# A change to a kernel

A Trainium2 kernel in Tile. Each change is traced through the code before it is run; then its result is given, and at the end why.

## The inputs

From the reference program:

~~~python
D_MODEL = 2048
BATCH = 1
SEQ = 256
DEPTH = 1
GRID_W = 64
HEAD_DIM = 128
N_HEADS = D_MODEL // HEAD_DIM
N_HEADS_NA = N_HEADS // 4
N_HEADS_DIL = N_HEADS - N_HEADS_NA
W_NA = N_HEADS_NA * HEAD_DIM
W_DIL = N_HEADS_DIL * HEAD_DIM
NA_ROWS = 8
NA_COLS = 16
NA_QCOLS = 16
NA_KCOLS = NA_QCOLS + NA_COLS
DIL_PAIRS = ((128, 1), (512, 4), (2048, 16))
D_FF = 5632
PLE_DIM = 256
ROPE_THETA = 10000.0
EPS = 1e-6
NEG = -1e30
kernel_name = "hymba_style_na_dilated_macaron_encoder"
_drawn_inputs = setup_inputs
def setup_inputs(seed: int = 0) -> dict:
    key = jax.random.key(seed)
    ks = jax.random.split(key, 24)
    D = D_MODEL
    f32 = jnp.float32
    def nrm(k, shape, scale):
        return jax.random.normal(k, shape, f32) * scale
    def gain(k):
        return 1.0 + 0.05 * jax.random.normal(k, (DEPTH, D), f32)
    return {
        "x": nrm(ks[0], (BATCH, SEQ, D), 1.0),
        "p": nrm(ks[1], (DEPTH, BATCH, SEQ, PLE_DIM), 1.0),
        "ffn1_pre_g": gain(ks[2]),
        "ffn1_w_gate": nrm(ks[3], (DEPTH, D, D_FF), D ** -0.5),
        "ffn1_w_up": nrm(ks[4], (DEPTH, D, D_FF), D ** -0.5),
        "ffn1_w_down": nrm(ks[5], (DEPTH, D_FF, D), D_FF ** -0.5),
        "ffn1_post_g": gain(ks[6]),
        "mix_pre_g": gain(ks[7]),
        "w_qkv": nrm(ks[8], (DEPTH, D, 3 * D), D ** -0.5),
        "na_rpb": nrm(ks[9], (DEPTH, N_HEADS_NA, 2 * NA_ROWS - 1, 2 * NA_COLS - 1), 0.1),
        "out_g": gain(ks[10]),
        "w_o": nrm(ks[11], (DEPTH, D, D), D ** -0.5),
        "mix_post_g": gain(ks[12]),
        "ffn2_pre_g": gain(ks[13]),
        "ffn2_w_gate": nrm(ks[14], (DEPTH, D, D_FF), D ** -0.5),
        "ffn2_w_up": nrm(ks[15], (DEPTH, D, D_FF), D ** -0.5),
        "ffn2_w_down": nrm(ks[16], (DEPTH, D_FF, D), D_FF ** -0.5),
        "ffn2_post_g": gain(ks[17]),
        "ple_pre_g": gain(ks[18]),
        "w_ple_gate": nrm(ks[19], (DEPTH, D, D), D ** -0.5),
        "w_ple_proj": nrm(ks[20], (DEPTH, PLE_DIM, D), PLE_DIM ** -0.5),
        "ple_post_g": gain(ks[21]),
    }
def setup_inputs(seed=0):
    import zlib
    import numpy as np
    out = dict(_drawn_inputs(seed))
    spreads = {}
    factors = {'ffn2_pre_g': 2.84, 'ffn2_post_g': 4.12, 'ple_pre_g': 18.896, 'ple_post_g': 3.03}
    for name, (base, spread) in spreads.items():
        noise = np.random.default_rng([zlib.crc32(name.encode()), seed]).standard_normal(out[name].shape)
        drawn = base * np.exp(spread * noise) if base else spread * noise
        out[name] = __import__('jax').numpy.asarray(drawn.astype(out[name].dtype))
    for name, factor in factors.items():
        out[name] = (out[name] * factor).astype(out[name].dtype)
    return out
~~~

## The kernel

This version passes the check below.

~~~python
from contextlib import ExitStack
import concourse.bass as bass
import concourse.tile as tile
from concourse import mybir
from concourse.masks import make_identity
from concourse._compat import with_exitstack
F32 = mybir.dt.float32
F32R = mybir.dt.float32r
AF = mybir.ActivationFunctionType
ALU = mybir.AluOpType
AX = mybir.AxisListType
PSUM = bass.MemoryType.PSUM
P = 128
D = 2048
S = 256
NT = S // P
DFF = 5632
PLE = 256
HD = 128
GW = 64
NB = 512
KB = NB // P
EPS = 1e-6
SUPER = 8
MID = 3
ROWS = (0, 1, 2, 3, 8, 9, 10, 11), (4, 5, 6, 7, 12, 13, 14, 15)
RQ = len(ROWS[0])
BIG = 3.0e38
@with_exitstack
def encoder_layer(ctx: ExitStack, tc: tile.TileContext, a: dict, out: bass.AP):
    nc = tc.nc
    const = ctx.enter_context(tc.tile_pool(name="const", bufs=1))
    resid = ctx.enter_context(tc.tile_pool(name="resid", bufs=1))
    acts = ctx.enter_context(tc.tile_pool(name="acts", bufs=1))
    wpool = ctx.enter_context(tc.tile_pool(name="wpool", bufs=3))
    work = ctx.enter_context(tc.tile_pool(name="work", bufs=2))
    small = ctx.enter_context(tc.tile_pool(name="small", bufs=4))
    ps_acc = ctx.enter_context(tc.tile_pool(name="ps_acc", bufs=4, space=PSUM))
    ps_tr = ctx.enter_context(tc.tile_pool(name="ps_tr", bufs=2, space=PSUM))
    ps_o = ctx.enter_context(tc.tile_pool(name="ps_o", bufs=2, space=PSUM))
    small.tile([P, 16], F32, name="align", bufs=1)
    ident = const.tile([P, P], F32, name="ident")
    make_identity(nc, ident)
    mhalf = const.tile([P, 16], F32, name="mhalf")
    nc.gpsimd.memset(mhalf, -0.5)
    unread = const.tile([P, NB], mybir.dt.bfloat16, name="unread")
    nc.scalar.activation(mhalf[:, 15:], mhalf[:, :1], AF.Copy, scale=mhalf[:, :1])
    def new_raw(name="raw"):
        return wpool.tile([P, 2, NB], F32, name=name, tag="raw", bufs=4)
    def load_rows(w, r0, n, c0):
        raw = new_raw()
        rows_ = w[r0 : r0 + n * P, c0 : c0 + NB]
        raw_loads.append(nc.sync.dma_start(raw[:, :n], rows_.rearrange("(k p) n -> p k n", p=P)))
        return raw
    def split(raw):
        n, m = raw.shape[1:]
        wh = wpool.tile([P, 2, NB], F32R, name="wh", bufs=6)[:, :, :m]
        wl = wpool.tile([P, 2, NB], F32R, name="wl", bufs=6)[:, :, :m]
        splits[:] = [
            nc.scalar.copy(wh[:, :n], raw),
            nc.vector.tensor_tensor(wl[:, :n], raw, wh[:, :n].bitcast(F32), op=ALU.subtract),
        ]
        return [(wh[:, i], wl[:, i]) for i in range(n)]
    def load_parts(w, r0, nk, c0):
        parts = []
        for k0 in range(0, nk, 2):
            n = min(2, nk - k0)
            parts += split(load_rows(w, r0 + k0 * P, n, c0)[:, :n])
        return parts
    def mac(acc, xs, parts, first=False, last=False, low_last=False):
        if low_last:
            for i, ((xh, xl), (wh, wl)) in enumerate(zip(xs, parts)):
                nc.tensor.matmul(acc, xh, wh, start=first and i == 0, stop=False)
                nc.tensor.matmul(acc, xh, wl, start=False, stop=False)
            for i, ((xh, xl), (wh, wl)) in enumerate(zip(xs, parts)):
                nc.tensor.matmul(acc, xl, wh, start=False, stop=last and i == len(parts) - 1)
            return
        for i, ((xh, xl), (wh, wl)) in enumerate(zip(xs, parts)):
            lead, tail = first and i == 0, last and i == len(parts) - 1
            nc.tensor.matmul(acc, xh, wh, start=lead, stop=False, skip_group_check=True)
            nc.tensor.matmul(acc, xl, wh, start=False, stop=False, skip_group_check=True)
            nc.tensor.matmul(acc, xh, wl, start=False, stop=tail, skip_group_check=True)
    def of_tile(lhs, t):
        tok = slice(t * P, (t + 1) * P)
        return [(hi[:, tok], lo[:, tok]) for hi, lo in lhs]
    later, raw_loads, splits, ffn_pool, sums_pool = [], [], [], [None], [None]
    block_order = []
    def block_tile(i, shape, name, dtype=F32):
        return ffn_pool[0].tile(shape, dtype, name=name, tag=f"raw_b{block_order[i]}", bufs=1)
    def product(
        acc, lhs, w, r0, c0, first=True, last=True, steps=None, ahead=None, mid=None, jobs=True, low_last=False
    ):
        nk = len(lhs)
        s0 = 0
        for n in steps or [nk % SUPER] * (nk % SUPER > 0) + [SUPER] * (nk // SUPER):
            if ahead is not None:
                ahead(s0)
            parts = load_parts(w, r0 + s0 * P, n, c0)
            for t in range(NT):
                xs = of_tile(lhs[s0 : s0 + n], t)
                lead, tail = first and s0 == 0, last and s0 + n == nk
                cut = n - MID if mid is not None and t == NT - 1 and s0 + n == nk else 0
                if cut > 0:
                    mac(acc[t], xs[:cut], parts[:cut], first=lead)
                    lead = False
                if mid is not None and t == NT - 1 and s0 + n == nk:
                    mid()
                cut = max(cut, 0)
                mac(acc[t], xs[cut:], parts[cut:], first=lead, last=tail, low_last=low_last)
            s0 += n
            if jobs:
                run_later()
    def halves(lhs, a_, b_):
        n = len(lhs) // 2
        for r0 in range(0, n, KB):
            both = [(acc, load_parts(w, r0 * P, KB, c0)) for acc, w, c0 in (a_, b_)]
            for t in range(NT):
                xs = of_tile(lhs[r0 : r0 + KB], t)
                for acc, parts in both:
                    mac(acc[t], xs, parts, first=r0 == 0, low_last=True)
        run_later()
        for acc, w, c0 in (a_, b_):
            product(acc, lhs[n:], w, n * P, c0, first=False, steps=[KB, KB], low_last=True)
    def run_later():
        for job in later:
            job()
        later.clear()
    def pair_product(lhs, sums, wa, ca, wb, cb, fill, apart):
        def bank(name):
            return ps_acc.tile([P, NB], F32, name=f"pair_{name}", tag="acc")
        rq = RQ - 2 * apart
        rows1, rows2 = ([lhs[k] for k in ks[:rq]] for ks in ROWS)
        a11, a12, a22 = of_tile(rows1, 0), of_tile(rows2, 0), of_tile(rows2, 1)
        s1, s2, s3, s4 = (x[:rq] for x in sums)
        def spans(step):
            for k0, k1 in ((0, KB), (KB, rq)):
                for k in range(k0, k1, step):
                    yield k, min(k + step, k1)
        def weight_rows(w, j, c, k0, k1):
            r0 = ROWS[j][k0] * P
            return w[r0 : r0 + (k1 - k0) * P, c : c + NB].rearrange("(k p) n -> p k n", p=P)
        def blocks(w, j, c, i):
            raw = block_tile(i, [P, RQ, NB], "raw_b")
            for k0, k1 in spans(KB):
                raw_loads.append(nc.sync.dma_start(raw[:, k0:k1], weight_rows(w, j, c, k0, k1)))
            return raw
        def add_rows(raw, w, j, c):
            for k0, k1 in spans(2):
                nc.gpsimd.dma_start(raw[:, k0:k1], weight_rows(w, j, c, k0, k1), accum_op=ALU.add)
        def split_rows(raw):
            return sum((split(raw[:, k : min(k + 2, rq)]) for k in range(0, rq, 2)), [])
        def add(x, y):
            n = 2 if apart else 4
            for k in range(0, rq, n):
                j = slice(k, min(k + n, rq))
                nc.vector.tensor_tensor(x[:, j], x[:, j], y[:, j], op=ALU.add)
        def combine(out_, x, y, op):
            nc.vector.tensor_tensor(out_, x, y, op=op)
        def copied(name, x):
            t = ffn_pool[0].tile([P, NB], F32, name=name, tag="part", bufs=3)
            nc.scalar.copy(t, x)
            return t
        def rest(w, c, accs_, i, first=False):
            ks = [x[i] for x in ROWS]
            raw = new_raw()
            rows_ = w[:, c : c + NB].rearrange("(k p) n -> p k n", p=P)
            raw_loads.append(nc.sync.dma_start(raw, rows_[:, ks[0] : ks[1] + 1 : ks[1] - ks[0]]))
            parts = split(raw)
            for t, acc in accs_:
                mac(acc, of_tile([lhs[k] for k in ks], t), parts, first=first)
        if apart:
            g0, g1, u0, u1 = (bank(x) for x in ("g0", "g1", "u0", "u1"))
            rest(wb, cb, [(1, u1), (0, u0)], RQ - 1, first=True)
            run_later()
            ra1, rb2 = blocks(wa, 0, ca, 0), blocks(wb, 1, cb, 1)
            mac(g1, a11, split_rows(ra1), first=True)
            p1 = copied("p1", g1)
            add_rows(ra1, wb, 0, cb)
            mac(u0, s4, split_rows(rb2))
            rest(wb, cb, [(1, u1), (0, u0)], RQ - 2)
            fill()
            mac(g0, s1, split_rows(ra1), first=True)
            p5 = copied("p5", g0)
            add(ra1, rb2)
            add_rows(rb2, wb, 0, cb)
            fill()
            ra2 = blocks(wa, 1, ca, 2)
        else:
            ra1 = blocks(wa, 0, ca, 0)
            g0, g1 = bank("g0"), bank("g1")
            mac(g0, a11, split_rows(ra1), first=True)
            nc.scalar.copy(g1, g0)
            add_rows(ra1, wb, 0, cb)
            run_later()
            ra2 = blocks(wa, 1, ca, 1)
            fill()
            mac(g0, a12, split_rows(ra2))
            rb2 = blocks(wb, 1, cb, 2)
            u0, u1 = bank("u0"), bank("u1")
            mac(u0, s1, split_rows(ra1), first=True)
            nc.scalar.copy(u1, u0)
            add(ra1, rb2)
            fill()
            mac(u0, s4, split_rows(rb2))
            add_rows(rb2, wb, 0, cb)
            fill()
        mac(g1, s2, split_rows(ra1))
        t4 = ra1 if apart else ra2
        add(t4, ra2 if apart else ra1)
        u0_ = copied("u0_s", g1)
        if apart:
            combine(u0_, u0_, p5, ALU.subtract)
        combine(u0_, u0, u0_, ALU.subtract)
        fill()
        mac(g1, s3, split_rows(rb2))
        if apart:
            u1_ = p5
            combine(u1_, u1_, g1, ALU.subtract)
            combine(u1_, u1, u1_, ALU.add)
            mac(g0, a12, split_rows(ra2), first=True)
        else:
            u1_ = copied("u1_s", g1)
            combine(u1_, u1, u1_, ALU.subtract)
        mac(g1, a22, split_rows(t4))
        if apart:
            rest(wa, ca, [(0, g0), (1, g1)], RQ - 2)
            rest(wa, ca, [(0, g0), (1, g1)], RQ - 1)
            combine(p1, g0, p1, ALU.add)
            g0 = p1
            fill()
        block_order[:] = [block_order[i] for i in ((1, 2, 0) if apart else (0, 2, 1))]
        return (g0, g1), (u0_, u1_)
    def accs(name):
        return [ps_acc.tile([P, NB], F32, name=f"{name}{t}", tag="acc") for t in range(NT)]
    def gain(pool, g, c0, name, tag, bufs):
        t = pool.tile([P, NB], F32, name=name, tag=tag, bufs=bufs)
        nc.sync.dma_start(t, bass.AP(tensor=g.tensor, offset=g.offset + c0, ap=[[0, P], [1, NB]]))
        return t
    def rsqrt_mean(v, n, scale):
        m = small.tile([P, 1], F32, name="m")
        r = small.tile([P, 1], F32, name="r", bufs=12)
        c = scale * scale
        nc.vector.tensor_reduce(m, v, axis=AX.X, op=ALU.add)
        nc.vector.tensor_scalar(m, m, c / n, c * EPS, op0=ALU.mult, op1=ALU.add)
        nc.gpsimd.tensor_tensor(r, m, mhalf[:, :1], op=ALU.pow)
        return r
    def squares(x, acc_col):
        nc.scalar.activation(unread, x, AF.Square, accum_out=acc_col)
    def transposed_split(x, hi, lo, t, g=None, pool=work, tag="sq", bufs=2):
        tr = ps_tr.tile([P, KB, P], F32, name="tr", tag="tr")
        for k in range(KB):
            nc.tensor.transpose(tr[:, k], x[:, k * P : (k + 1) * P], ident)
        tok = slice(t * P, (t + 1) * P)
        if g is not None:
            y = pool.tile([P, KB, P], F32, name="y_g", tag=tag, bufs=bufs)
            nc.vector.tensor_tensor(y, tr, g.unsqueeze(2).broadcast_to([P, KB, P]), op=ALU.mult)
            tr = y
        nc.scalar.copy(hi[:, :, tok], tr)
        nc.vector.tensor_tensor(lo[:, :, tok], tr, hi[:, :, tok].bitcast(F32), op=ALU.subtract)
        return tr
    def token_sums(*parts):
        n_all = sum(p_[0].shape[1] for p_ in parts)
        hi = resid.tile([P, 2, 2, n_all, P], F32R, name="sums_h", tag="h")
        lo = sums_pool[0].tile([P, 2, 2, n_all, P], F32R, name="sums_l", tag="sums_l", bufs=1)
        k0 = 0
        for a11, a12, a21, a22 in parts:
            n = a11.shape[1]
            y = [work.tile([P, 2, 2, P], F32, name="y_s", tag="sq")[:, :, :n] for _ in range(2)]
            nc.vector.tensor_tensor(y[0][:, 0], a21, a22, op=ALU.subtract)
            nc.vector.tensor_tensor(y[0][:, 1], y[0][:, 0], a11, op=ALU.subtract)
            nc.vector.tensor_tensor(y[1][:, 0], a11, a21, op=ALU.subtract)
            nc.vector.tensor_tensor(y[1][:, 1], a12, y[0][:, 1], op=ALU.add)
            for i in range(2):
                hi_, lo_ = (x[:, i, :, k0 : k0 + n] for x in (hi, lo))
                nc.scalar.copy(hi_, y[i])
                nc.vector.tensor_tensor(lo_, y[i], hi_.bitcast(F32), op=ALU.subtract)
            k0 += n
        return [
            [(hi[:, i, j, k], lo[:, i, j, k]) for k in range(n_all)]
            for i in range(2)
            for j in range(2)
        ]
    def new_split(pool, name, bufs):
        hi = pool.tile([P, KB, S], F32R, name=f"{name}_h", tag=f"{name}_h", bufs=bufs)
        lo = pool.tile([P, KB, S], F32R, name=f"{name}_l", tag=f"{name}_l", bufs=bufs)
        return hi, lo
    def rows(blocks):
        return [(hi[:, k], lo[:, k]) for hi, lo in blocks for k in range(KB)]
    dram = ctx.enter_context(tc.tile_pool(name="dram", bufs=1, space=bass.MemoryType.DRAM))
    h_kept = dram.tile([P, NT, D], F32, name="h_kept")
    stream = [None]
    def load_stream(src):
        h = stream[0] = resid.tile([P, NT, D], F32, name="h", tag="h")
        for t in range(NT):
            nc.sync.dma_start(h[:, t], src(t))
    row_g = const.tile([P, 5, D // P], F32, name="row_g")
    nc.sync.dma_start(row_g, a["row_gT"].rearrange("p (i k) -> p i k", i=5))
    xT = a["xT"].rearrange("(k p) s -> p k s", p=P)
    x_blocks = [new_split(acts, "u", D // NB) for _ in range(D // NB)]
    x_first, x_kept = [], []
    def load_x(k):
        if k % 2:
            return
        hi, lo = (u[:, k % KB : k % KB + 2] for u in x_blocks[k // KB])
        if k == 0:
            x_kept.append(block_tile(2, [P, RQ, 2, S], "xb"))
        xb = x_kept[0][:, k // 2]
        nc.sync.dma_start(xb, xT[:, k : k + 2])
        for i in range(2):
            g = row_g[:, 0, k + i : k + i + 1]
            nc.scalar.activation(hi[:, i], xb[:, i], AF.Copy, scale=g)
            nc.vector.scalar_tensor_tensor(
                lo[:, i], xb[:, i], g, hi[:, i].bitcast(F32), op0=ALU.mult, op1=ALU.subtract
            )
        x_first.append(xb)
    def load_h(k):
        t = k // KB - 1
        if not 0 <= t < NT:
            return
        xr = [new_raw() for _ in range(2)]
        with tc.issue_after(raw_loads[-1].ins):
            for i in range(2):
                rows_ = a["x"][t * P : (t + 1) * P, i * 2 * NB : (i + 1) * 2 * NB]
                nc.sync.dma_start(xr[i], rows_.rearrange("p (b n) -> p b n", n=NB))
        x_factors.append(prenorm_factor([xr[b // 2][:, b % 2] for b in range(D // NB)]))
    x_factors = []
    def prenorm_factor(x):
        ss = small.tile([P, D // NB], F32, name="ssh")
        for b in range(D // NB):
            squares(x[b], ss[:, b : b + 1])
        return rsqrt_mean(ss, D, 1.0)
    last_f = {}
    def residual(fg, ssf, scale, blocks, rs, g, sums=None, y_pool=None):
        blocks += [new_split(acts, "u", D // NB) for _ in range(D // NB)]
        r, y0 = [], []
        h = stream[0]
        for b0 in range(0, D // NB, 2):
            for t in range(NT):
                if b0 == 0:
                    r.append(rsqrt_mean(ssf[t], D, scale))
                for b in range(b0, b0 + 2):
                    cols = slice(b * NB, (b + 1) * NB)
                    fg_t = last_f.pop(t) if b == D // NB - 1 and t in last_f else fg[:, t, cols]
                    nc.vector.scalar_tensor_tensor(
                        h[:, t, cols], fg_t, r[t], h[:, t, cols], op0=ALU.mult, op1=ALU.add
                    )
                    y = transposed_split(
                        h[:, t, cols], *blocks[b], t, g[:, b * KB : (b + 1) * KB],
                        **(dict(pool=y_pool, tag="y0", bufs=8) if y_pool is not None else {}),
                    )
                    y0.append(y)
                if sums is not None and b0:
                    nc.gpsimd.dma_start(h_kept[:, t], h[:, t])
                yield
        later.append(
            lambda: rs.extend(
                prenorm_factor([h[:, t, b * NB : (b + 1) * NB] for b in range(D // NB)]) for t in range(NT)
            )
        )
        if sums is not None:
            later.append(
                lambda: sums.extend(
                    token_sums(
                        *([y[:, i : i + 2] for y in y0[j : j + 4]] for j in (0, 4) for i in (0, 2)),
                    )
                )
            )
    def square_sums():
        return [small.tile([P, D // NB], F32, name="ssf") for _ in range(NT)]
    def swiglu(pool, f, ssf, res, blocks, rs, sums, w_gate, w_up, w_down, g_post, src):
        lhs = rows(blocks)
        ffn_pool[0] = pool
        block_order[:] = 1, 2, 0
        def gated(x, t):
            y = work.tile([P, NB], F32, name="gs", tag="sq")
            nc.scalar.activation(y, x, AF.Silu, scale=rs[t])
            return y
        def open_down(b, pool_=ps_o, tag="o"):
            acc = open_[b] = [pool_.tile([P, NB], F32, name=f"down{t}", tag=tag) for t in range(NT)]
            if b in begun:
                for t in range(NT):
                    nc.scalar.copy(acc[t], f[:, t, b * NB : (b + 1) * NB])
        def scaled_out(b, t, acc, gp):
            f_t = f[:, t, b * NB : (b + 1) * NB]
            squares(acc, ssf[t][:, b : b + 1])
            if b == D // NB - 1:
                f_t = last_f[t] = pool.tile([P, NB], F32, name="fg", tag="part", bufs=3)
            nc.vector.tensor_tensor(f_t, acc, gp, op=ALU.mult)
        def down(nb, b, hid, first=True, last=True, **bank):
            if first:
                open_down(b, **bank)
            acc = open_[b]
            first = first and b not in begun
            parts = load_parts(w_down, nb * NB, KB, b * NB)
            for t in range(NT):
                mac(acc[t], of_tile(rows([hid]), t), parts, first=first, last=last)
                if last:
                    nc.scalar.copy(f[:, t, b * NB : (b + 1) * NB], acc[t])
            if last:
                begun.add(b)
        nbs, waiting, open_, left, begun = DFF // NB, [], {}, {}, set()
        def downs(nb, b, hid):
            steps = [] if b not in left else [lambda x=left.pop(b): down(x[0], b, x[1], last=False)]
            return steps + [lambda first=not steps: down(nb, b, hid, first=first)]
        def fill():
            if waiting and (job := waiting.pop(0)) is not None:
                job()
        for nb in range(nbs):
            c0 = nb * NB
            if True:
                if nb > 0:
                    gate, up = pair_product(lhs, sums, w_gate, c0, w_up, c0, fill, nb == 1)
                    if nb == nbs - 1:
                        load_stream(src)
                    gs = [gated(gate[t], t) for t in range(NT)]
                else:
                    gate, up = accs("gate"), accs("up")
                    if rs is None:
                        steps = [1, 1, 2, 4, 4, 4]
                        def ahead_gate(k):
                            for j in range(k, k + (4 if k >= KB else 1)):
                                load_x(j)
                        def ahead_up(k):
                            load_h(k)
                            if k == KB:
                                with tc.issue_after(splits[0].ins), tc.issue_after(splits[1].ins):
                                    for i, x in enumerate(x_first):
                                        g = row_g[:, 0, 2 * i : 2 * i + 2].unsqueeze(2).broadcast_to([P, 2, S])
                                        nc.vector.tensor_tensor(x, x, g, op=ALU.mult)
                                    half = [slice(t * P, (t + 1) * P) for t in range(NT)]
                                    xk = x_kept[0].rearrange("p i j s -> p (i j) s")
                                    sums[:] = token_sums(
                                        *(
                                            [xk[:, r0 : r0 + n, h_] for h_ in half for r0 in (i, j)]
                                            for i, j, n in ((0, 4, 2), (2, 6, 2), (8, 12, 2), (10, 14, 2))
                                        )
                                    )
                        product(gate, lhs, w_gate, 0, c0, steps=steps, ahead=ahead_gate)
                        product(up, lhs, w_up, 0, c0, steps=[4] * 4, ahead=ahead_up)
                        rs = x_factors
                        gs = [gated(gate[t], t) for t in range(NT)]
                    else:
                        halves(lhs, (gate, w_gate, c0), (up, w_up, c0))
                        gs = [gated(gate[t], t) for t in range(NT)]
                if nb < nbs - 1:
                    hid = new_split(pool, "hid", 2)
                else:
                    both = block_tile(0, [P, 2, KB, S], "hid_2", F32R)
                    hid = both[:, 0], both[:, 1]
                for t in range(NT):
                    y = up[t] if nb > 0 else pool.tile([P, NB], F32, name="hm", tag="part", bufs=3)
                    nc.vector.scalar_tensor_tensor(y, up[t], rs[t], gs[t], op0=ALU.mult, op1=ALU.mult)
                    later.append(lambda y=y, s_=hid, t=t: transposed_split(y, *s_, t))
            if nb < nbs - 1:
                now = (0, 1, 2) if nb == 0 else (3, 2) if nb % 2 else (0, 1)
                waiting = sum((downs(nb, b, hid) for b in now), [])
                if nb == 1: waiting.insert(1, None)
                left.update({b: (nb, hid) for b in range(D // NB) if b not in now})
        for b in (0, 1):
            down(left[b][0], b, left[b][1], last=False, **(dict(pool_=ps_acc, tag="acc") if b else {}))
            if b == 0:
                run_later()
        hrows = rows([hid])
        gains = block_tile(1, [P, D // NB, NB], "gains")
        nc.sync.dma_start(gains, bass.AP(tensor=g_post.tensor, offset=g_post.offset, ap=[[0, P], [NB, D // NB], [1, NB]]))
        for cols in ((0,), (1, 2, 3)):
            blocks_ = []
            for b in cols:
                gp = gains[:, b]
                if b > 1:
                    open_down(b, **(dict(pool_=ps_acc, tag="acc") if b == 2 else {}))
                blocks_.append((b, gp, open_[b], load_parts(w_down, nb * NB, KB, b * NB)))
            for t in range(NT):
                for b, gp, acc, parts in blocks_:
                    mac(acc[t], of_tile(hrows, t), parts, last=True)
                    scaled_out(b, t, acc[t], gp)
    def embedding_rows():
        p_raw = new_raw("p_raw")
        nc.sync.dma_start(p_raw[:, :, :S], a["pT"].rearrange("(k p) s -> p k s", p=P))
        return split(p_raw[:, :, :S])
    p_kept = dram.tile([P, NT * 2, NB], F32, name="p_kept")
    with tc.tile_pool(name="ffn1", bufs=2) as pool:
        f = pool.tile([P, NT, D], F32, name="f", bufs=1)
        sums_pool[0] = pool
        ssf, u_blocks, u_rs = square_sums(), [], []
        res = residual(f, ssf, 2.0, u_blocks, u_rs, row_g[:, 1])
        swiglu(
            pool, f, ssf, res, x_blocks, None, [],
            a["ffn1_w_gate"], a["ffn1_w_up"], a["ffn1_w_down"], a["ffn1_post_g"],
            lambda t: a["x"][t * P : (t + 1) * P],
        )
        p_rows, p_out = embedding_rows(), block_tile(2, [P, 2 * NT, NB], "pp_s")
        for b in range(2):
            acc = [ps_acc.tile([P, NB], F32, name=f"pp{t}", tag="acc") for t in range(NT)]
            product(acc, p_rows, a["w_ple_proj"], 0, b * NB, jobs=False)
            for t in range(NT):
                nc.scalar.copy(p_out[:, b * NT + t], acc[t])
                nc.gpsimd.dma_start(p_kept[:, b * NT + t], p_out[:, b * NT + t])
        list(res)
    rs = u_rs
    mix = ctx.enter_context(ExitStack())
    pool = mix.enter_context(tc.tile_pool(name="mix", bufs=1))
    with ExitStack() as att:
        mconst = att.enter_context(tc.tile_pool(name="mconst", bufs=1))
        attn = att.enter_context(tc.tile_pool(name="attn", bufs=1))
        dil_bias = mconst.tile([P, NT, S], F32, name="dil_bias")
        nc.sync.dma_start(dil_bias, a["dil_bias"].rearrange("(t p) k -> p t k", p=P))
        rope = mconst.tile([P, NT, 2, HD], F32, name="rope")
        nc.sync.dma_start(rope, a["rope"].rearrange("(t p) c d -> p t c d", p=P))
        lhs = rows(u_blocks)
        rq = []
        def query_factor():
            for t in range(NT):
                r = small.tile([P, 1], F32, name="rq", bufs=2)
                nc.vector.tensor_scalar(r, rs[t], HD**-0.5, 0.0, op0=ALU.mult, op1=ALU.add)
                rq.append(r)
        later.append(query_factor)
        def heads_transposed(acc, fac, rotate, name):
            hi, lo = (attn.tile([P, KB, S], F32R, name=f"{name}_{x}") for x in "hl")
            def turn(y, t):
                tr = ps_tr.tile([P, KB, P], F32, name="tr", tag="tr")
                for k in range(KB):
                    nc.tensor.transpose(tr[:, k], y[:, k].rearrange("p a d -> p (a d)"), ident)
                tok = slice(t * P, (t + 1) * P)
                nc.scalar.copy(hi[:, :, tok], tr)
                nc.vector.tensor_tensor(lo[:, :, tok], tr, hi[:, :, tok].bitcast(F32), op=ALU.subtract)
            for t in range(NT):
                y = attn.tile([P, KB, 2, HD // 2], F32, name="y", tag="y", bufs=2)
                src = acc[t].rearrange("p (h a d) -> p h a d", a=2, d=HD // 2)
                if rotate:
                    z = work.tile([P, KB, 2, HD // 2], F32, name="z", tag="sq")
                    cos = rope[:, t, 0].unsqueeze(1).broadcast_to([P, KB, HD])
                    nsin = rope[:, t, 1, : HD // 2].unsqueeze(1).broadcast_to([P, KB, HD // 2])
                    sin = rope[:, t, 1, HD // 2 :].unsqueeze(1).broadcast_to([P, KB, HD // 2])
                    nc.vector.scalar_tensor_tensor(
                        y.rearrange("p h a d -> p h (a d)"), acc[t].rearrange("p (h d) -> p h d", d=HD),
                        fac[t], cos, op0=ALU.mult, op1=ALU.mult,
                    )
                    nc.vector.scalar_tensor_tensor(
                        z[:, :, 0], src[:, :, 1], fac[t], nsin, op0=ALU.mult, op1=ALU.mult
                    )
                    nc.vector.scalar_tensor_tensor(
                        z[:, :, 1], src[:, :, 0], fac[t], sin, op0=ALU.mult, op1=ALU.mult
                    )
                    nc.vector.tensor_tensor(y, y, z, op=ALU.add)
                else:
                    nc.scalar.activation(y, src, AF.Copy, scale=fac[t])
                later.append(lambda y=y, t=t: turn(y, t))
            return hi, lo
        def attend(qT, kT, v, bias, o_split, g):
            for t in range(NT):
                tok = slice(t * P, (t + 1) * P)
                o = ps_o.tile([P, KB, HD], F32, name="o", tag="o")
                den = small.tile([P, KB], F32, name="den")
                for h0 in range(0, KB, 2):
                    sc = ps_tr.tile([P, 2, S], F32, name="sc", tag="tr")
                    pr = attn.tile([P, 2, S], F32, name="pr", bufs=2)
                    for j in range(2):
                        hh = h0 + j
                        for i, (x, y) in enumerate(((0, 0), (1, 0), (0, 1))):
                            nc.tensor.matmul(
                                sc[:, j], qT[x][:, hh, tok], kT[y][:, hh], start=i == 0, stop=i == 2
                            )
                    for j in range(2):
                        hh = h0 + j
                        sb = attn.tile([P, S], F32, name="sb", bufs=2)
                        nmax = small.tile([P, 1], F32, name="nmax")
                        nc.vector.tensor_tensor_reduce(
                            sb, sc[:, j], bias(t, hh), -1.0, BIG,
                            op0=ALU.add, op1=ALU.min, accum_out=nmax,
                        )
                        nc.scalar.activation(
                            pr[:, j], sb, AF.Exp, bias=nmax, scale=-1.0, accum_out=den[:, hh : hh + 1]
                        )
                    pt = ps_tr.tile([P, 2, NT, P], F32, name="pt", tag="tr")
                    for j in range(2):
                        for kt in range(NT):
                            nc.tensor.transpose(pt[:, j, kt], pr[:, j, kt * P : (kt + 1) * P], ident)
                    pts = attn.tile([P, 2, NT, P], F32, name="pts", bufs=2)
                    nc.scalar.copy(pts, pt)
                    for j in range(2):
                        hh = h0 + j
                        for kt in range(NT):
                            nc.tensor.matmul(
                                o[:, hh], pts[:, j, kt], v[:, kt, hh * HD : (hh + 1) * HD],
                                start=kt == 0, stop=kt == NT - 1,
                            )
                sq = work.tile([P, KB, HD], F32, name="sq", tag="sq")
                nc.scalar.activation(sq, o, AF.Square)
                ss = small.tile([P, KB], F32, name="sso")
                nc.vector.tensor_reduce(ss, sq, axis=AX.X, op=ALU.add)
                d2 = small.tile([P, KB], F32, name="d2")
                nc.vector.scalar_tensor_tensor(d2, den, HD * EPS, den, op0=ALU.mult, op1=ALU.mult)
                nc.vector.tensor_tensor(ss, ss, d2, op=ALU.add)
                nc.vector.tensor_scalar(ss, ss, 1.0 / HD, 0.0, op0=ALU.mult, op1=ALU.add)
                ro = small.tile([P, KB], F32, name="ro")
                nc.gpsimd.tensor_tensor(ro, ss, mhalf[:, :KB], op=ALU.pow)
                on = attn.tile([P, KB, HD], F32, name="on", bufs=2)
                nc.vector.tensor_tensor(
                    on, o, ro.unsqueeze(2).broadcast_to([P, KB, HD]), op=ALU.mult
                )
                on = on.rearrange("p h d -> p (h d)")
                later.append(lambda on=on, t=t: transposed_split(on, *o_split, t, g, pool=pool, tag="y0"))
        def masked_bias():
            na_mask = attn.tile([P, NT, S], F32, name="na_mask", tag="y", bufs=2)
            nc.sync.dma_start(na_mask, a["na_mask"].rearrange("(t p) k -> p t k", p=P))
            na_bias = [
                pool.tile([P, KB, S], F32, name="na_bias", tag=f"hid_{x}", bufs=4) for x in "hl"
            ]
            for t in range(NT):
                nc.sync.dma_start(na_bias[t], a["na_bias"][t * P : (t + 1) * P].rearrange("p (h k) -> p h k", h=KB))
                mask = na_mask[:, t].unsqueeze(1).broadcast_to([P, KB, S])
                nc.vector.tensor_tensor(na_bias[t], na_bias[t], mask, op=ALU.add)
            return na_bias
        w_na, w_dil = 4 * HD, 12 * HD
        o_blocks = []
        for g in range(4):
            if g == 0:
                c = (0, w_na, 2 * w_na)
            else:
                c = tuple(3 * w_na + i * w_dil + (g - 1) * NB for i in range(3))
            if g == 0:
                acc, acc_k = accs("q"), accs("k")
                halves(lhs, (acc, a["w_qkv"], c[0]), (acc_k, a["w_qkv"], c[1]))
                na_bias = masked_bias()
                qT = heads_transposed(acc, rq, g > 0, "qT")
                kT = heads_transposed(acc_k, rs, g > 0, "kT")
            else:
                acc = accs("q")
                product(acc, lhs, a["w_qkv"], 0, c[0])
                qT = heads_transposed(acc, rq, g > 0, "qT")
                acc = accs("k")
                product(acc, lhs, a["w_qkv"], 0, c[1])
                kT = heads_transposed(acc, rs, g > 0, "kT")
            acc = accs("v")
            product(acc, lhs, a["w_qkv"], 0, c[2])
            v = attn.tile([P, NT, NB], F32, name="v")
            for t in range(NT):
                nc.scalar.activation(v[:, t], acc[t], AF.Copy, scale=rs[t])
            o_split = new_split(pool, "hid", 4)
            if g == 0:
                bias = lambda t, hh: na_bias[t][:, hh]
            else:
                bias = lambda t, hh: dil_bias[:, t]
            attend(qT, kT, v, bias, o_split, row_g[:, 4, g * KB : (g + 1) * KB])
            o_blocks.append(o_split)
    lhs = rows(o_blocks)
    ffn2 = ctx.enter_context(ExitStack())
    f_pool = sums_pool[0] = ffn2.enter_context(tc.tile_pool(name="f2", bufs=1, side="right"))
    pool2 = mix.enter_context(tc.tile_pool(name="mix_f", bufs=1))
    f = f_pool.tile([P, NT, D], F32, name="f")
    ssf, u_blocks, u_sums, rs = square_sums(), [], [], []
    res = residual(f, ssf, 1.0, u_blocks, rs, row_g[:, 2], u_sums, pool2)
    early = 12
    def mix_out(b, acc, t, gp):
        squares(acc[t], ssf[t][:, b : b + 1])
        nc.vector.tensor_tensor(f[:, t, b * NB : (b + 1) * NB], acc[t], gp, op=ALU.mult)
    started = []
    for b in range(2):
        acc = accs("mo")
        product(acc, lhs[:early], a["w_o"], 0, b * NB, last=False, jobs=b > 0)
        started.append(acc)
    for b in range(D // NB):
        gp = gain(pool2, a["mix_post_g"], b * NB, "g_post", "gain", 2)
        acc = started[b] if b < 2 else accs("mo")
        def mid():
            mix_out(b, acc, 0, gp)
            if b == D // NB - 1:
                next(res)
        k0 = early if b < 2 else 0
        product(acc, lhs[k0:], a["w_o"], k0 * P, b * NB, first=k0 == 0, mid=mid)
        mix_out(b, acc, 1, gp)
    list(res)
    mix.close()
    with tc.tile_pool(name="ffn2", bufs=2) as pool:
        f = f_pool.tile([P, NT, D], F32, name="f")
        ssf, ple_blocks, ple_rs = square_sums(), [], []
        res = residual(f, ssf, 2.0, ple_blocks, ple_rs, row_g[:, 3])
        swiglu(
            pool, f, ssf, res, u_blocks, rs, u_sums,
            a["ffn2_w_gate"], a["ffn2_w_up"], a["ffn2_w_down"], a["ffn2_post_g"],
            lambda t: h_kept[:, t],
        )
        p_rows = embedding_rows()
        list(res)
    pool = ctx.enter_context(tc.tile_pool(name="ple", bufs=1))
    f_pool.tile([P, 120], F32, name="align")
    pp = []
    for n, pool_, tag in ((RQ, f_pool, "sums_l"), (NT * D // NB - RQ, pool, "pp")):
        y = pool_.tile([P, n, NB], F32, name="pp", tag=tag)
        pp += [y[:, i] for i in range(n)]
    for i in range(2 * NT):
        nc.sync.dma_start(pp[i], p_kept[:, i])
    for b in range(2, D // NB):
        acc = accs("pp")
        product(acc, p_rows, a["w_ple_proj"], 0, b * NB)
        for t in range(NT):
            nc.scalar.copy(pp[b * NT + t], acc[t])
    rs = ple_rs
    lhs = rows(ple_blocks)
    h = stream[0]
    z = pool.tile([P, NT, D], F32, name="z")
    ssz = square_sums()
    for b in range(D // NB):
        cols = slice(b * NB, (b + 1) * NB)
        gp = gain(pool, a["ple_post_g"], b * NB, "g_post", "gain", 2)
        if b < 2:
            if b == 0:
                pg = [accs("pg"), accs("pg")]
                halves(lhs, *((pg[i], a["w_ple_gate"], i * NB) for i in range(2)))
            acc = pg[b]
        else:
            acc = accs("pg")
            product(acc, lhs, a["w_ple_gate"], 0, b * NB)
        for t in range(NT):
            s = pool.tile([P, NB], F32, name="sig", bufs=2)
            nc.scalar.activation(s, acc[t], AF.Sigmoid, scale=rs[t])
            nc.vector.tensor_tensor(s, s, pp[b * NT + t], op=ALU.mult)
            squares(s, ssz[t][:, b : b + 1])
            nc.vector.tensor_tensor(z[:, t, cols], s, gp, op=ALU.mult)
    for t in range(NT):
        r = rsqrt_mean(ssz[t], D, 1.0)
        for b in range(D // NB):
            cols = slice(b * NB, (b + 1) * NB)
            nc.vector.scalar_tensor_tensor(
                z[:, t, cols], z[:, t, cols], r, h[:, t, cols], op0=ALU.mult, op1=ALU.add
            )
            nc.sync.dma_start(out[t * P : (t + 1) * P, cols], z[:, t, cols])
def _shape_constants():
    import numpy as np
    inv = np.float32(10000.0) ** (-np.arange(0, HD, 2, dtype=np.float32) / np.float32(HD))
    ang = np.arange(S, dtype=np.float32)[:, None] * inv.astype(np.float32)[None, :]
    cos, sin = np.cos(ang).astype(np.float32), np.sin(ang).astype(np.float32)
    rope = np.stack([cos, cos, -sin, sin], axis=1).reshape(S, 2, HD)
    i, j = np.arange(S)[:, None], np.arange(S)[None, :]
    count = np.zeros((S, S), np.int64)
    for window, dil in ((128, 1), (512, 4), (2048, 16)):
        reach = window // (2 * dil)
        count += ((i - j) % dil == 0) & (np.abs(i // dil - j // dil) <= reach)
    dil_bias = np.where(count > 0, np.log(np.maximum(count, 1)), -1e30).astype(np.float32)
    qc, kc = np.arange(S)[:, None] % GW, np.arange(S)[None, :] % GW
    q0 = np.clip(qc - 8, 0, GW - 16)
    na_mask = np.where((kc >= q0) & (kc < q0 + 16), 0.0, -1e30).astype(np.float32)
    return {"rope": rope, "dil_bias": dil_bias, "na_mask": na_mask}
def _bias_rows(rpb):
    import numpy as np
    i, j = np.arange(S)[:, None], np.arange(S)[None, :]
    dr = j // GW - i // GW + 7
    dc = np.clip(j % GW - i % GW + 15, 0, 30)
    return rpb[:, dr, dc].transpose(1, 0, 2).reshape(S, -1)
_WEIGHTS = [
    "ffn1_w_gate", "ffn1_w_up", "ffn1_w_down", "w_qkv", "w_o",
    "ffn2_w_gate", "ffn2_w_up", "ffn2_w_down", "w_ple_gate", "w_ple_proj",
]
_ROW_GAINS = ["ffn1_pre_g", "mix_pre_g", "ffn2_pre_g", "ple_pre_g", "out_g"]
_GAINS = ["ffn1_post_g", "mix_post_g", "ffn2_post_g", "ple_post_g"]
def kernel(**inputs):
    import numpy as np
    import concourse.bacc as bacc
    from concourse.bass_utils import run_bass_kernel_spmd
    x = np.asarray(inputs["x"])[0]
    arrays = {
        "x": x,
        "xT": x.T,
        "pT": np.asarray(inputs["p"])[0, 0].T,
        "row_gT": np.concatenate(
            [np.asarray(inputs[n])[0].reshape(D // P, P).T for n in _ROW_GAINS], axis=1
        ),
        "na_bias": _bias_rows(np.asarray(inputs["na_rpb"])[0]),
    }
    for name in _WEIGHTS + _GAINS:
        arrays[name] = np.asarray(inputs[name])[0]
    arrays.update(_shape_constants())
    arrays = {k: np.ascontiguousarray(v) for k, v in arrays.items()}
    nc = bacc.Bacc("TRN2", target_bir_lowering=False, num_devices=1, dynamic_dma_scratch_size=2048)
    aps = {
        k: nc.dram_tensor(f"in_{k}", v.shape, mybir.dt.from_np(v.dtype), kind="ExternalInput").ap()
        for k, v in arrays.items()
    }
    out = nc.dram_tensor("out", (S, D), F32, kind="ExternalOutput").ap()
    with tile.TileContext(nc) as tc:
        encoder_layer(tc, aps, out)
    r = run_bass_kernel_spmd(nc, [{f"in_{k}": v for k, v in arrays.items()}], core_ids=[0])
    return r.results[0]["out"].reshape(1, S, D)
~~~

## The check

Each version is built for the chip and then run in the instruction-level simulator with its race detector on. The run must end, and the outputs must be finite and agree with the reference within bounds. A version can fail by a data race, a semaphore race, a deadlock, NaN or inf, wrong values, a read of memory that it has not written, or a refusal by the build. The simulator fills memory that was never written with NaN and refuses most reads of bytes that still belong to an earlier tile. Tile gives a tile its slot at its first write; tiles of one tag take their slots in the order in which the code first writes them, while other ready work may be reordered; a deadlock over slots is found when the kernel is built.

## Change 1, to the kernel above

~~~diff
--- before.py
+++ after.py
@@ -260,8 +260,12 @@
         return tr
     def token_sums(*parts):
         n_all = sum(p_[0].shape[1] for p_ in parts)
-        hi = resid.tile([P, 2, 2, n_all, P], F32R, name="sums_h", tag="h")
-        lo = sums_pool[0].tile([P, 2, 2, n_all, P], F32R, name="sums_l", tag="sums_l", bufs=1)
+        if 2 * n_all <= KB * 2:
+            both = resid.tile([P, 2, 2, 2, n_all, P], F32R, name="sums_m", tag="h")
+            hi, lo = both[:, 0], both[:, 1]
+        else:
+            hi = resid.tile([P, 2, 2, n_all, P], F32R, name="sums_h", tag="h")
+            lo = sums_pool[0].tile([P, 2, 2, n_all, P], F32R, name="sums_l", tag="sums_l", bufs=1)
         k0 = 0
         for a11, a12, a21, a22 in parts:
             n = a11.shape[1]
@@ -330,7 +334,7 @@
             squares(x[b], ss[:, b : b + 1])
         return rsqrt_mean(ss, D, 1.0)
     last_f = {}
-    def residual(fg, ssf, scale, blocks, rs, g, sums=None, y_pool=None):
+    def residual(fg, ssf, scale, blocks, rs, g, sums=None, y_pool=None, keep=False):
         blocks += [new_split(acts, "u", D // NB) for _ in range(D // NB)]
         r, y0 = [], []
         h = stream[0]
@@ -349,7 +353,7 @@
                         **(dict(pool=y_pool, tag="y0", bufs=8) if y_pool is not None else {}),
                     )
                     y0.append(y)
-                if sums is not None and b0:
+                if (keep or sums is not None) and b0:
                     nc.gpsimd.dma_start(h_kept[:, t], h[:, t])
                 yield
         later.append(
@@ -483,7 +487,7 @@
         f = pool.tile([P, NT, D], F32, name="f", bufs=1)
         sums_pool[0] = pool
         ssf, u_blocks, u_rs = square_sums(), [], []
-        res = residual(f, ssf, 2.0, u_blocks, u_rs, row_g[:, 1])
+        res = residual(f, ssf, 2.0, u_blocks, u_rs, row_g[:, 1], keep=True)
         swiglu(
             pool, f, ssf, res, x_blocks, None, [],
             a["ffn1_w_gate"], a["ffn1_w_up"], a["ffn1_w_down"], a["ffn1_post_g"],
@@ -595,12 +599,12 @@
                 nc.vector.tensor_scalar(ss, ss, 1.0 / HD, 0.0, op0=ALU.mult, op1=ALU.add)
                 ro = small.tile([P, KB], F32, name="ro")
                 nc.gpsimd.tensor_tensor(ro, ss, mhalf[:, :KB], op=ALU.pow)
-                on = attn.tile([P, KB, HD], F32, name="on", bufs=2)
+                on = attn.tile([P, KB, HD], F32, name="on", bufs=1)
                 nc.vector.tensor_tensor(
                     on, o, ro.unsqueeze(2).broadcast_to([P, KB, HD]), op=ALU.mult
                 )
                 on = on.rearrange("p h d -> p (h d)")
-                later.append(lambda on=on, t=t: transposed_split(on, *o_split, t, g, pool=pool, tag="y0"))
+                later.append(lambda on=on, t=t: transposed_split(on, *o_split, t, g, pool=pool, tag="y0", bufs=1))
         def masked_bias():
             na_mask = attn.tile([P, NT, S], F32, name="na_mask", tag="y", bufs=2)
             nc.sync.dma_start(na_mask, a["na_mask"].rearrange("(t p) k -> p t k", p=P))
@@ -612,6 +616,64 @@
                 mask = na_mask[:, t].unsqueeze(1).broadcast_to([P, KB, S])
                 nc.vector.tensor_tensor(na_bias[t], na_bias[t], mask, op=ALU.add)
             return na_bias
+        def feature_sums():
+            y = [pool.tile([P, KB, S], F32, name="y_u", tag="hid_h", bufs=4) for _ in range(2)]
+            for x, (hi, lo) in zip(y, u_blocks):
+                nc.vector.tensor_tensor(x, hi.bitcast(F32), lo.bitcast(F32), op=ALU.add)
+            half = [slice(t * P, (t + 1) * P) for t in range(NT)]
+            return token_sums(*([x[:, i : i + 2, h_] for h_ in half for x in y] for i in (0, 2)))
+        def pair_heads(sums, w, ca, cb, between):
+            def bank(name):
+                return ps_acc.tile([P, NB], F32, name=name, tag="acc")
+            def rows_of(j, c, k0=0, n=KB):
+                r0 = (j * KB + k0) * P
+                return w[r0 : r0 + n * P, c : c + NB].rearrange("(k p) n -> p k n", p=P)
+            def block(j, c):
+                raw = attn.tile([P, KB, NB], F32, name="raw_b", bufs=3)
+                raw_loads.append(nc.sync.dma_start(raw, rows_of(j, c)))
+                return raw
+            def add_rows(raw, j, c):
+                for k in range(0, KB, 2):
+                    nc.gpsimd.dma_start(raw[:, k : k + 2], rows_of(j, c, k, 2), accum_op=ALU.add)
+            def split_rows(raw):
+                return split(raw[:, :2]) + split(raw[:, 2:])
+            def output(x, y):
+                t = attn.tile([P, NB], F32, name="pair_s", bufs=2)
+                nc.scalar.copy(t, y)
+                nc.vector.tensor_tensor(t, x, t, op=ALU.subtract)
+                return t
+            a11, a12, a22 = of_tile(lhs[:KB], 0), of_tile(lhs[KB : 2 * KB], 0), of_tile(lhs[KB : 2 * KB], 1)
+            s1, s2, s3, s4 = sums
+            ra1 = block(0, ca)
+            g0, g1 = bank("q0"), bank("q1")
+            mac(g0, a11, split_rows(ra1), first=True)
+            nc.scalar.copy(g1, g0)
+            add_rows(ra1, 0, cb)
+            ra2, rb2 = block(1, ca), block(1, cb)
+            between()
+            mac(g0, a12, split_rows(ra2))
+            u0, u1 = bank("k0"), bank("k1")
+            mac(u0, s1, split_rows(ra1), first=True)
+            nc.scalar.copy(u1, u0)
+            nc.vector.tensor_tensor(ra1, ra1, rb2, op=ALU.add)
+            mac(u0, s4, split_rows(rb2))
+            add_rows(rb2, 0, cb)
+            product((u0, u1), lhs[2 * KB :], w, 2 * KB * P, cb, first=False, steps=[KB, KB])
+            mac(g1, s2, split_rows(ra1))
+            nc.vector.tensor_tensor(ra2, ra2, ra1, op=ALU.add)
+            k0 = output(u0, g1)
+            mac(g1, s3, split_rows(rb2))
+            k1 = output(u1, g1)
+            product((g0, g1), lhs[2 * KB :], w, 2 * KB * P, ca, first=False, steps=[KB, KB])
+            mac(g1, a22, split_rows(ra2))
+            return (g0, g1), (k0, k1)
+        def values(c0):
+            acc = accs("v")
+            product(acc, lhs, a["w_qkv"], 0, c0)
+            v = attn.tile([P, NT, NB], F32, name="v")
+            for t in range(NT):
+                nc.scalar.activation(v[:, t], acc[t], AF.Copy, scale=rs[t])
+            return v
         w_na, w_dil = 4 * HD, 12 * HD
         o_blocks = []
         for g in range(4):
@@ -626,17 +688,17 @@
                 qT = heads_transposed(acc, rq, g > 0, "qT")
                 kT = heads_transposed(acc_k, rs, g > 0, "kT")
             else:
-                acc = accs("q")
-                product(acc, lhs, a["w_qkv"], 0, c[0])
-                qT = heads_transposed(acc, rq, g > 0, "qT")
-                acc = accs("k")
-                product(acc, lhs, a["w_qkv"], 0, c[1])
-                kT = heads_transposed(acc, rs, g > 0, "kT")
-            acc = accs("v")
-            product(acc, lhs, a["w_qkv"], 0, c[2])
-            v = attn.tile([P, NT, NB], F32, name="v")
-            for t in range(NT):
-                nc.scalar.activation(v[:, t], acc[t], AF.Copy, scale=rs[t])
+                out_ = []
+                def value():
+                    out_.append(values(c[2]))
+                acc, acc_k = pair_heads(u_sums, a["w_qkv"], c[0], c[1], value)
+                kT = heads_transposed(acc_k, rs, True, "kT")
+                qT = heads_transposed(acc, rq, True, "qT")
+                v = out_[0]
+                run_later()
+            if g == 0:
+                v = values(c[2])
+                u_sums = feature_sums()
             o_split = new_split(pool, "hid", 4)
             if g == 0:
                 bias = lambda t, hh: na_bias[t][:, hh]
@@ -644,6 +706,7 @@
                 bias = lambda t, hh: dil_bias[:, t]
             attend(qT, kT, v, bias, o_split, row_g[:, 4, g * KB : (g + 1) * KB])
             o_blocks.append(o_split)
+    load_stream(lambda t: h_kept[:, t])
     lhs = rows(o_blocks)
     ffn2 = ctx.enter_context(ExitStack())
     f_pool = sums_pool[0] = ffn2.enter_context(tc.tile_pool(name="f2", bufs=1, side="right"))
~~~

### Trace

1. The hunks in order.
   - `token_sums`: for small `n_all`, one tile `sums_m` in `resid` tag "h" holds hi and lo.
   - `residual`: new `keep`, which stores h to DRAM `h_kept`. FFN1 passes `keep=True`.
   - `attend`: `on` goes from `bufs=2` to 1, and tag "y0" of `mix` goes to 1.
   - New `feature_sums` (tag "hid_h"), `pair_heads` (`raw_b` x3, `pair_s` x2, four `ps_acc` banks) and `values`.
   - Groups 1 to 3 use `pair_heads`; group 0 builds `u_sums` after its values.
   - After attention, `load_stream` refills "h" from `h_kept`.

2. Does the branch pick the right layout? FFN1 and FFN2 pass four parts of n=2, so n_all=8 and 16 <= 8 is false: the old path. `feature_sums` passes two parts, so n_all=4 and 8 <= 8 holds. `sums_m` is 2·2·2·4·128·4 = 16384 bytes, and `h` is 2·2048·4 = 16384. The slot keeps its size, and `both[:, 0]` has the shape `[P,2,2,4,P]` that the loop expects.

3. Is the residual in "h" lost when `sums_m` takes its slot? The FFN1 generator updates columns 0 to 1023 at b0=0 for both t. At b0=2 it updates the rest, then issues `nc.gpsimd.dma_start(h_kept[:, t], h[:, t])`, so the row is complete. The `prenorm_factor` squares in `later`, which also read old h, are traced by `halves` in group 0 before `feature_sums`. The release waits for all of them. `residual` is a generator: `h = stream[0]` executes at the first `next(res)`, after the new `load_stream`, so it binds the refilled tile. The mix residual then overwrites `h_kept` after that read, with the tracked order, and FFN2 reads it as before.

4. Are the operands of the sums right? `y[0] = hi + lo` of block 0 (rows 0..511) and y[1] is block 1. The part order `for h_ in half for x in y` gives a11, a12, a21, a22 as token half by row block, matching `a11, a12, a22` in `pair_heads`. The bitcasts read F32R bytes as F32, as `hi_.bitcast(F32)` does.

5. Algebra, with A1 and A2 the q weights of the two row blocks and B1 and B2 the k weights. g0 = a11·A1, copied to g1. ra1 becomes A1+B1. g0 += a12·A2. u0 = s1(A1+B1), copied to u1. ra1 becomes A1+B1+B2. u0 += s4·B2. rb2 becomes B1+B2. g1 += s2(A1+B1+B2), k0 = u0−g1.
   - With s1=a21−a22, s2=s1−a11, s4=a12+s2: u0−g1 = s1(A1+B1) + (a12+s2)B2 − a11A1 − s2(A1+B1+B2). The A1 terms are s1−a11−s2 = 0, B1 gives s1−s2 = a11, and B2 gives a12. Correct.
   - k1 = s1(A1+B1) − a11A1 − s2(A1+B1+B2) − (a11−a21)(B1+B2). A1: 0. B1: a11−a11+a21 = a21. B2: −s2−a11+a21 = a22. Correct.
   - g1 finally adds a22(A2+A1+B1+B2). A1: a11+s2+a22 = a21; A2: a22; B1: s2+s3+a22 = 0; B2 is the same. Correct.

6. Do rows 1024..2047 land once each? The u product comes before `output(u0, g1)`, so both k0 and k1 receive it. The q product comes after k1 has been taken, so it does not leak into k. Both use `lhs[2 * KB :]` (8 entries) and r0=1024, steps 4+4.

7. Are the PSUM copies accumulated onto? `nc.scalar.copy(g1, g0)` sets no written-bit. The Trainium skill, on PSUM, says that the bits stay as earlier matmuls left them. Every earlier use of a `ps_acc` bank writes all 512 columns and 128 partitions by matmul, so the bits are set and g1 and u1 accumulate. No `start` hits those banks meanwhile, because two live tiles never share a bank.

8. Four banks: g0 and g1 hold two, `between()` takes two for v, and the ScalarE activations release them, after which u0 and u1 take them. Before group 2, group 1's g0/g1 are freed by the q rotations. No loop appears.

9. Can tag "y" deadlock? k writes y0 and y1, then q writes two more with `bufs=2`, while k's turns sit in `later`. The explicit `run_later()` traces them right after. They need only ps_tr, kT_h and kT_l, none of which depends on q's y. Group 0 of the passing code has this same backlog (q and k y tiles ahead of every turn) and is built, so ready work does overtake a write that waits on a slot.

10. `on` with one buffer: the t=1 write waits for the transposes of t=0, deferred to the next product. Do those transposes wait on t=1? They need a "tr" slot after t=1's sc and pt, which do not use `on`; one y0 slot; and `o_split` slots. `o` of t=1 keeps one of two ps_o banks meanwhile, harmlessly. For the last group, the b=0 output product has `jobs=False` but uses only `lhs[:12]`, blocks 0 to 2; b=1 runs the jobs after its first step. `attn` closes before that, so `on` of t=1 may get its slot late. The printed lines do not show how a closed pool's late tile is placed, though deferred reads after closing already existed.

11. "hid_h" with 4 slots: na_bias, y_u x2, o0; then o1 to o3 take slots freed by `feature_sums` and group 0's `attend`. "hid_l": na_bias, o0..o2, then o3 after na_bias. Neither waits on a later tile.

12. Space in the mix phase.
    - `attn`: q/k 16384, y 4096, pr 4096, sb 2048, pts 4096, on 2048, v 4096, raw_b 24576, pair_s 4096 = 65536 bytes.
    - `mix` 32768+2048 and `mconst` 4096 bring it to 104448.
    - FFN1's pool: raw_b tags 49152, f 16384, sums_l 16384, part 6144, hid 16384 = 104448. Equal.
    - The other pools are common to both, so it fits where FFN1 already fits. Later phases do not grow.

13. Weight blocks: `raw_b` has three buffers and three tiles a group. The accumulating DMAs on ra1 and rb2 follow the splits that read the old values, and the DMA page's warning about another access of the same bytes is met by tile dependencies on the same tile. Destinations keep partitions in dim 0. `add_rows(rb2, ...)` also follows the `ra1 += rb2` read.

14. Engine legality: `output` subtracts an SBUF tile from one PSUM input, within VectorE's limit of one. The rotation reads SBUF k tiles and PSUM q tiles. `pair_s` is rewritten in the next group only after the rotation reads. GpSimd touches no PSUM.

15. Weighing: no step led to a fault. The riskiest new access is `sums_m` in h's slot, closed by the `keep` store together with `load_stream(lambda t: h_kept[:, t])` ahead of the first `next(res)`. Doubt remains over `on` with one buffer across the pool's closing, and over rounding in the q/k sums. The forecast is a pass.

Verdict before the run: it passes the check (chance of passing: 80 in 100).

### Result

The version passed the check.

## Why change 1 passed

A near version read memory that it had not written, or went out of bounds:

~~~text
RuntimeError: Attempt to read data for sbuf tensor qT_h_6982 (id: 1274) accessed memory that's potentially conflicting with
  - qT_h_6141 (line 523, id: 1106)
~~~

From that version to this one:

~~~diff
--- before.py
+++ after.py
@@ -696,4 +696,5 @@
                 qT = heads_transposed(acc, rq, True, "qT")
                 v = out_[0]
+                run_later()
             if g == 0:
                 v = values(c[2])
~~~

The easiest break is the trace order of the head transposes. `heads_transposed` only allocates `hi` and `lo`. Their writes sit in `turn`, queued by `later.append(lambda y=y, t=t: turn(y, t))`. `attend` reads `qT[x][:, hh, tok]` as soon as it is called.

In the earlier kernel the v `product` stood between the two and ran the jobs still queued. It still does in group 0, through `v = values(c[2])`. In groups 1 to 3 v is computed in `between()`, inside `pair_heads`, before either `heads_transposed` call. No product is left before `attend`. The added `run_later()` after `v = out_[0]` traces all four turns first.

The near version differs only by that line. Its message fits: a read of `qT_h_6982` finds bytes that conflict with `qT_h_6141`, another tile of the same name. The reader is likely a score matmul in `attend`, and the tiles likely belong to successive groups; the message names neither. Tile tracks accesses as traced, so a read traced before its write gets no wait for it.

On a chip. No chip run of this version is shown, and a pass in the simulator leaves that open.

The trace in hindsight. The forecast was right. The deciding line appears only in step 9, "The explicit `run_later()` traces them right after", and there it answers a slot question. The trace never asked who writes qT and kT before `attend`, so the main risk was passed over. Recounted: `attn` 65536 bytes; mix phase and FFN1 104448 bytes each; `sums_m` 16384; the q and k algebra holds. Step 10 rested on an unseen builder rule for a late tile of a closed pool. The pass settles that doubt for the build, and the rounding doubt of step 15 for the check's inputs.

To carry over. When a change moves or removes a call that drains a deferred job list, check that every tile those jobs write is still written, in trace order, before its first reader, in each branch of the loop separately.
